# A change to a kernel

A Trainium2 kernel in raw Bass for eight cores. Each change is traced through the code before it is run; then its result is given, and at the end why.

## The reference

~~~python
import jax, jax.numpy as jnp
from jax import lax
import numpy as np
D_MODEL = 2048
BATCH = 4
SEQ = 4096
DEPTH = 1
POOL_WIDTH = D_MODEL // 2
POOL_WINDOWS = (2, 4, 8, 16)
N_POOL_GROUPS = len(POOL_WINDOWS)
POOL_GROUP = POOL_WIDTH // N_POOL_GROUPS
CONV_WIDTH = D_MODEL // 2
CONV_KERNEL = 31
D_FF = ((8 * D_MODEL // 3 + 255) // 256) * 256
N_BRANCHES = 2
IN_WIDTH = POOL_WIDTH + 2 * CONV_WIDTH + N_BRANCHES * D_MODEL
FFN_RESIDUAL_WEIGHT = 0.5
EPS = 1e-6
kernel_name = "gated_pool_conformer_macaron_block"
def rmsnorm(x, g):
    xf = x.astype(jnp.float32)
    y = xf * lax.rsqrt(jnp.mean(xf * xf, axis=-1, keepdims=True) + EPS)
    return (y * g.astype(jnp.float32)).astype(x.dtype)
def layernorm(x, g, b):
    xf = x.astype(jnp.float32)
    mu = jnp.mean(xf, axis=-1, keepdims=True)
    var = jnp.mean(jnp.square(xf - mu), axis=-1, keepdims=True)
    y = (xf - mu) * lax.rsqrt(var + EPS)
    return (y * g.astype(jnp.float32) + b.astype(jnp.float32)).astype(x.dtype)
def swiglu_ffn(h, w_in, w_out):
    gate, up = jnp.split(h @ w_in, 2, axis=-1)
    return (jax.nn.silu(gate) * up) @ w_out
def causal_multiscale_pool(u):
    S = u.shape[1]
    uf = u.astype(jnp.float32)
    cs = jnp.pad(jnp.cumsum(uf, axis=1), ((0, 0), (1, 0), (0, 0)))
    t = jnp.arange(S)
    outs = []
    for g, w in enumerate(POOL_WINDOWS):
        sl = slice(g * POOL_GROUP, (g + 1) * POOL_GROUP)
        lo = jnp.maximum(t + 1 - w, 0)
        window_sum = cs[:, 1:, sl] - jnp.take(cs[:, :, sl], lo, axis=1)
        count = jnp.minimum(t + 1, w).astype(jnp.float32)[None, :, None]
        outs.append(window_sum / count - uf[..., sl])
    return jnp.stack(outs, axis=2).astype(u.dtype)
def causal_depthwise_conv(u, k, b):
    C = u.shape[-1]
    y = lax.conv_general_dilated(
        u, k.reshape(CONV_KERNEL, 1, C).astype(u.dtype),
        window_strides=(1,), padding=[(CONV_KERNEL - 1, 0)],
        dimension_numbers=("NWC", "WIO", "NWC"), feature_group_count=C)
    return y + b
def mixer_block(h, w_in, b_in, pool_w_grp, pool_scale, pool_w_proj,
                conv_dw, conv_b, conv_ln_g, conv_ln_b, conv_w_proj, w_out):
    B, S, _ = h.shape
    z = h @ w_in + b_in
    u_pool = z[..., :POOL_WIDTH]
    u_conv = z[..., POOL_WIDTH:POOL_WIDTH + 2 * CONV_WIDTH]
    g_logits = z[..., POOL_WIDTH + 2 * CONV_WIDTH:]
    pooled = causal_multiscale_pool(u_pool)
    mixed = jnp.einsum("bsgc,gcd->bsgd", pooled, pool_w_grp).reshape(B, S, POOL_WIDTH)
    a = (mixed * pool_scale) @ pool_w_proj
    glu = u_conv[..., :CONV_WIDTH] * jax.nn.sigmoid(u_conv[..., CONV_WIDTH:])
    c = causal_depthwise_conv(glu, conv_dw, conv_b)
    c = jax.nn.silu(layernorm(c, conv_ln_g, conv_ln_b))
    bb = c @ conv_w_proj
    g_a, g_b = jnp.split(g_logits, N_BRANCHES, axis=-1)
    merged = jax.nn.sigmoid(g_a) * a + jax.nn.sigmoid(g_b) * bb
    return merged @ w_out
def setup_inputs(seed: int = 0) -> dict:
    key = jax.random.key(seed)
    ks = jax.random.split(key, 24)
    f32 = jnp.float32
    def nrm(k, shape, fan_in, scale=1.0):
        return (jax.random.normal(k, shape, f32) * (scale * fan_in ** -0.5)).astype(f32)
    def gain(k, shape):
        return (1.0 + 0.02 * jax.random.normal(k, shape, f32)).astype(f32)
    L = DEPTH
    return {
        "x": jax.random.normal(ks[0], (BATCH, SEQ, D_MODEL), f32),
        "ffn1_norm": gain(ks[1], (L, D_MODEL)),
        "ffn1_w_in": nrm(ks[2], (L, D_MODEL, 2 * D_FF), D_MODEL),
        "ffn1_w_out": nrm(ks[3], (L, D_FF, D_MODEL), D_FF),
        "mix_norm": gain(ks[4], (L, D_MODEL)),
        "w_in": nrm(ks[5], (L, D_MODEL, IN_WIDTH), D_MODEL),
        "b_in": (0.02 * jax.random.normal(ks[6], (L, IN_WIDTH), f32)).astype(f32),
        "pool_w_grp": nrm(ks[7], (L, N_POOL_GROUPS, POOL_GROUP, POOL_GROUP), POOL_GROUP),
        "pool_scale": gain(ks[8], (L, POOL_WIDTH)),
        "pool_w_proj": nrm(ks[9], (L, POOL_WIDTH, D_MODEL), POOL_WIDTH),
        "conv_dw": nrm(ks[10], (L, CONV_KERNEL, CONV_WIDTH), CONV_KERNEL),
        "conv_b": (0.02 * jax.random.normal(ks[11], (L, CONV_WIDTH), f32)).astype(f32),
        "conv_ln_g": gain(ks[12], (L, CONV_WIDTH)),
        "conv_ln_b": (0.02 * jax.random.normal(ks[13], (L, CONV_WIDTH), f32)).astype(f32),
        "conv_w_proj": nrm(ks[14], (L, CONV_WIDTH, D_MODEL), CONV_WIDTH),
        "w_out": nrm(ks[15], (L, D_MODEL, D_MODEL), D_MODEL),
        "ffn2_norm": gain(ks[16], (L, D_MODEL)),
        "ffn2_w_in": nrm(ks[17], (L, D_MODEL, 2 * D_FF), D_MODEL),
        "ffn2_w_out": nrm(ks[18], (L, D_FF, D_MODEL), D_FF),
        "final_norm": gain(ks[19], (D_MODEL,)),
    }
def reference(x, ffn1_norm, ffn1_w_in, ffn1_w_out, mix_norm, w_in, b_in,
              pool_w_grp, pool_scale, pool_w_proj, conv_dw, conv_b, conv_ln_g, conv_ln_b,
              conv_w_proj, w_out, ffn2_norm, ffn2_w_in, ffn2_w_out, final_norm):
    for l in range(DEPTH):
        x = x + FFN_RESIDUAL_WEIGHT * swiglu_ffn(rmsnorm(x, ffn1_norm[l]), ffn1_w_in[l], ffn1_w_out[l])
        x = x + mixer_block(rmsnorm(x, mix_norm[l]), w_in[l], b_in[l],
                            pool_w_grp[l], pool_scale[l], pool_w_proj[l],
                            conv_dw[l], conv_b[l], conv_ln_g[l], conv_ln_b[l],
                            conv_w_proj[l], w_out[l])
        x = x + FFN_RESIDUAL_WEIGHT * swiglu_ffn(rmsnorm(x, ffn2_norm[l]), ffn2_w_in[l], ffn2_w_out[l])
    return rmsnorm(x, final_norm)
~~~

## The kernel

This version passes the check below. Parts that the changes do not touch are left out, as marked.

~~~python
from collections import deque
from contextlib import ExitStack
import numpy as np
import concourse.bass as bass
import concourse.mybir as mybir
from concourse.bass_utils import run_bass_kernel_spmd
F32 = mybir.dt.float32
BF16 = mybir.dt.bfloat16
F16 = mybir.dt.float16
AF = mybir.ActivationFunctionType
ALU = mybir.AluOpType
D = 2048
# ... lines 13 to 20 left out
CHUNKS = (7, 7, 8)
CBASE = (0, 14, 28)
POOLW = 1024
CONVW = 1024
# ... lines 25 to 65 left out
class Prog:
# ... lines 67 to 79 left out
    def _deps(self, eng, reads, writes):
        need = {}
        def add(tok):
            if tok is None:
# ... lines 84 to 87 left out
            if need.get(key, 0) < val:
# ... lines 89 to 102 left out
        for key, val in need.items():
            if self.seen[eng].get(key, 0) < val:
# ... lines 105 to 107 left out
    def op(self, eng, fn, reads=(), writes=(), semkey=None, incval=1):
        waits = self._deps(eng, reads, writes)
        key = semkey if semkey is not None else eng
# ... lines 111 to 146 left out
class Weights:
    def __init__(self, P, raw, dr, plan, staged):
# ... lines 149 to 151 left out
        self.after = {}
        self.asked = []
# ... lines 154 to 161 left out
        lo = self.pos + (self.pos % size)
        old = self.ends[self.freed - 1] if self.freed else 0
        return lo + size - old <= 2 * NRAW, lo, size
    def send(self, key):
        name, idx = key
        _, lo, size = self.fits(key)
# ... lines 168 to 174 left out
        if name in self.staged:
            assert self.staged[name][idx].w is not None
            self.P.op(SP, lambda e: e.dma_start(out=dst, in_=src), reads=[self.staged[name][idx]], writes=bufs,
                      semkey=self.semk[SP][h], incval=16)
        else:
            self.P.op(POOL, lambda e: e.dma_start(out=dst, in_=src), reads=self.after.get(len(self.units), ()),
                      writes=bufs, semkey=self.semk[POOL][h], incval=16)
        self.units.append(Unit(dst, bufs))
    def pump(self):
        if self.plan is None:
# ... lines 185 to 187 left out
    def get(self, name, idx):
        n = len(self.asked)
        self.asked.append((name, idx))
        if self.plan is None:
            self.send((name, idx))
        else:
            assert self.plan[n] == (name, idx)
            self.pump()
            assert len(self.units) > n
        return self.units[n]
    def release(self, k=1):
        self.freed += k
        self.pump()
def emit_program(nc, st, dr, plan):
    P = Prog(nc, st)
# ... lines 203 to 219 left out
    def view(lo, shape, dt):
        n = int(np.prod(shape))
        sz = 4 if dt is F32 else 2
        ap = BIG[:, lo // 4:(lo + n * sz) // 4]
        if dt is not F32:
# ... lines 225 to 234 left out
    HA, HB, HC = Half(), Half(), Half()
    HA.i, HA.T, HA.w, HA.np, HA.off = 0, TA, TA // 4, 2, HALO
    HB.i, HB.T, HB.w, HB.np, HB.off = 1, TB, TB // 2, 1, 0
    HC.i, HC.T, HC.w, HC.np, HC.off = 0, TB, TB // 2, 1, 0
    FG = ((0, 2), (2, 4), (4, 6), (6, 7))
    class Forms:
        def __init__(self, name, lo, w, np_):
            self.w = w
            v = view(lo, (8, np_, 7 * w), BF16).rearrange("p k n (f w) -> p k n f w", w=w)
            self.v = [v[:, :, p] for p in range(np_)]
            self.b = [[[region(f"{name}{p}_{k}_{g}", lo + ((k * np_ + p) * 7 + a) * w * 2, (z - a) * w * 2)
                        for g, (a, z) in enumerate(FG)] for k in range(8)] for p in range(np_)]
# ... lines 247 to 250 left out
    HFA = Forms("HFA", XA0, HA.w, 2)
    HIA = Forms("HIA", YA0, HA.w, 2)
    FX = Forms("FX", XB0, HB.w, 1)
    FY = Forms("FY", YB0, HB.w, 1)
# ... lines 255 to 263 left out
    UTA = [Tile4(f"uta{i}", UTA0 + i * 16 * HA.w, HA.w) for i in range(8)]
    UTB = [Tile4(f"utb{i}", UTB0 + i * 16 * HB.w, HB.w) for i in range(4)]
    XTA = [Tile4(f"xta{i}", XA0 + 33792 + i * 16 * HA.w, HA.w) for i in range(4)]
    XTX = [Tile4(f"xtx{i}", XB0 + i * 8192, HB.w) for i in range(7)]
    XTY = Tile4("xty", YB0 + 49152, HB.w)
# ... lines 269 to 280 left out
    THA = Temp("tha", THA0, HA.w)
    THB = Temp("thb", THB0, HB.w)
    class Row:
        def __init__(self, name, lo, n, dt=F32, m=1):
            sz = 4 if dt is F32 else 2
# ... lines 286 to 318 left out
        lo = (XB0 + 33792, YB0)[S]
        mx.MX = view(lo, (8, TB), BF16)
        mx.b_MX = [region(f"mx{S}_{j}", lo + j * TB * 2, TB * 2) for j in range(8)]
        lo = (XB0 + 33792 + 16384, YB0 + 49152)[S]
        mx.PLD = view(lo, (2, TB), BF16)
        mx.b_P = [region(f"pld{S}_{j}", lo + j * TB * 2, TB * 2) for j in range(2)]
        lo = (XB0 + 32768, YB0 + 7168)[S]
        mx.CN = view(lo, (8, TB), BF16)
        mx.b_CN = [region(f"cn{S}_{j}", lo + j * TB * 2, TB * 2) for j in range(8)]
        lo = (XB0, YB0 + 7168 + 16384)[S]
# ... lines 329 to 332 left out
    for n, (p, k) in enumerate((p, k) for p in range(2) for k in range(7 + (p == 0))):
        lo = YA0 + 4224 * n if n < 14 else THA0 + 4 * HA.w
# ... lines 335 to 339 left out
    for a in range(n):
        lo, hi, _ = marks[order[a]]
        for c in range(a + 1, n):
            l2, h2, b2 = marks[order[c]]
            if l2 >= hi:
# ... lines 345 to 350 left out
    W = Weights(P, raw, dr, plan, b_stage)
# ... lines 352 to 371 left out
    state = {"bank": 0, "tmp": 0, "stg": 0, "pe": 0.0, "dve": 0.0, "ut": 0, "mix": 0, "set": 0, "bg": 0.0, "slow": 0.0, "gate": "bg", "begun": False, "ffn": False, "cg2": False}
# ... lines 373 to 383 left out
    def nbank(hold=False):
        i = state["bank"]
        while i in held:
            i = (i + 1) % NBANK
        state["bank"] = (i + 1) % NBANK
# ... lines 389 to 391 left out
    def rot(key, lst):
        i = state[key] % len(lst)
        state[key] += 1
# ... lines 395 to 397 left out
    def vec(cost, fn, reads, writes):
        state["dve"] = max(state["dve"], state["pe"] - 3.0) + cost
# ... lines 400 to 415 left out
    def run_bg():
        while state["dve"] <= state["pe"]:
            for q, gate in ((bg, "bg"), (slow, "slow")):
                if q and state[gate] <= state["pe"]:
                    state["gate"] = gate
# ... lines 421 to 436 left out
    def later(us, fn):
        timed.append((state["pe"] + us, fn))
        timed.sort(key=lambda x: x[0])
    def idle(us):
        state[state["gate"]] = max(state["dve"], state["pe"]) + us
    def run_timed(key=None):
        while timed and (timed[0][0] <= state["pe"] or key in pending):
# ... lines 444 to 454 left out
    def mms(bank, w, pairs, reads, start, stop):
        run_timed()
        d = banks[bank][:, 0:w]
        def fn(e):
            ins = None
            last = len(pairs) - 1
            for i, (a, r) in enumerate(pairs):
                ins = e.matmul(d, a, r, start=(start and i == 0), stop=(stop and i == last), skip_group_check=True)
            return ins
        P.op(PE, fn, reads=reads, writes=[b_bank[bank]])
        state["pe"] += len(pairs) * (w / 2400.0 + 0.0025)
    def bk(bank, w):
        return banks[bank][:, 0:w]
    def ones_sum(rhs, rbufs, bank, w, start, stop):
        P.op(PE, lambda e: e.matmul(bk(bank, w), ONES[:], rhs, start=start, stop=stop),
             reads=rbufs + [b_ONES], writes=[b_bank[bank]])
        state["pe"] += 4 * w / 2400.0
# ... lines 472 to 487 left out
    def stats_later(h, T, us, then=None):
        pending.add(h)
        def fin():
            all_stats(h, T)
            pending.discard(h)
            if then is not None:
# ... lines 494 to 497 left out
    def make_sums(ws, sm, nk, part):
        L = nk * 128
        rq = ws.ap.rearrange("p (q l) -> p q l", q=4)
        rb = ws.bufs
        if part == 0:
            vt(c2(L), sm.d[:, 0:L], rq[:, 0, :], rq[:, 3, :], ALU.add, rb, [sm.b[2]])
        elif part == 1:
# ... lines 505 to 507 left out
    def arm(forms, ws):
        for B in (1, 2, 5, 6):
            mms(B, forms.w, [(ws.ap[:, 0:128], forms.rhs(3, 0, 0))], ws.bufs + [forms.buf(3, 0, 0)], True, True)
    def seven(ws, sm, nk, forms, tiles, nxt, mid=None, first=None, ahead=None):
        L = nk * 128
        w = forms.w
        rawv = ws.ap.rearrange("p (q l) -> p q l", q=4)
        for p in range(len(tiles)):
            lo = 4 * state["set"]
            state["set"] ^= 1
# ... lines 518 to 520 left out
            for step, ((kind, a), f) in enumerate(PRODUCTS):
                if kind == "raw":
                    A, rb = rawv[:, a, :], ws.bufs
                elif kind == "rs":
                    A, rb = sm.rs[:, a, :], sm.b[0:1]
                elif kind == "es":
# ... lines 527 to 533 left out
                cuts = () if first is None or p > 0 and len(first) == 1 else first
                if step == 0:
# ... lines 536 to 538 left out
                    begun = state["begun"]
                    state["begun"] = False
                    if ahead is not None and p == 0:
# ... lines 542 to 546 left out
                        state["begun"] = True
# ... lines 548 to 553 left out
                elif step == 1:
                    act(t[:, 0, :], bk(U, w), AF.Copy, [b_bank[U]], [tb[0]])
                elif step == 2:
# ... lines 557 to 559 left out
                elif step == 4:
# ... lines 561 to 563 left out
                elif step == 6:
# ... lines 565 to 569 left out
                if mid is not None:
                    mid(step, p)
                if nxt is not None and p == len(tiles) - 1 and step in (2, 4, 6):
# ... lines 573 to 576 left out
    def make_forms(forms, k, p, th=None):
        v, b = forms.v[p], forms.b[p][k]
        w = forms.w
        s = v[:, k, 0:2, :]
        x, bx = (v[:, k, 4:6, :], b[2]) if th is None else (th.t, th.b)
        vt(c2(2 * w), v[:, k, 2:4, :], x[:, ::-1, :], s, ALU.subtract, [b[0], bx], [b[1]])
        vt(c2(w), v[:, k, 6, :], v[:, k, 0, :], v[:, k, 1, :], ALU.add, [b[0]], [b[3]])
        vt(c2(2 * w), v[:, k, 4:6, :], s, x, ALU.add, [b[0], bx], [b[2]])
    def late_all():
        while late:
            late.popleft()()
    class Ffn:
        def __init__(self, nm, h, hf, hid, src, dst, un=False):
            self.un = un
            self.hold = {}
            win, self.h, self.hf, self.hid = nm + "_w_in", h, hf, hid
            self.src, self.dst = src, dst
            A = h is HA
            self.sm = SMA if A else SMB
            self.th = THA if A else THB
            self.ut = UTA if A else UTB
            self.n = 0
            self.sets = []
            for c, np_ in enumerate(CHUNKS):
                for i in range(np_):
                    for gu in range(2):
                        self.sets.append((win, 2 * (CBASE[c] // 2 + i) + gu, 8))
                for m in range(8):
                    self.sets.append((nm + "_o16", c * 8 + m, np_))
            self.slot = {}
            self.stop = None
            self.follow = None
            self.first = None
        def fetch(self, n):
            if n < len(self.sets) and n not in self.slot:
                name, idx, nk = self.sets[n]
                self.slot[n] = W.get(name, idx)
        def next_sums(self, part):
            n = self.n + 1
            if n == len(self.sets) and self.follow is not None:
                self.follow.sums(part)
            if n >= len(self.sets) or n == self.stop:
                return
            self.fetch(n)
            make_sums(self.slot[n], self.sm, self.sets[n][2], part)
        def sums(self, part):
            n = self.n
            self.fetch(n)
            make_sums(self.slot[n], self.sm, self.sets[n][2], part)
        def first_sums(self):
            for part in range(3):
                self.sums(part)
        def run_set(self, forms, tiles, mid=None, first=None, ahead=False):
            n = self.n
            if ahead and len(tiles) == 1:
                self.fetch(n + 1)
            unit = self.slot[n + (len(tiles) == 1)] if ahead else None
            seven(self.slot[n], self.sm, self.sets[n][2], forms, tiles, self.next_sums, mid, first, unit)
            self.n += 1
# ... lines 636 to 642 stand in the diff
                self.arm()
            for i in range(lo, CHUNKS[c] if hi is None else hi):
                while c == 0 and i in (2, 3) and len(each) > 8 * h.np * (3 - i):
                    each.popleft()()
                tg = [rot("ut", ut) for _ in range(h.np)]
                wait = {}
                def scale(p, t):
                    rs = RS[h.i][:, p * 2 * w:(p + 1) * 2 * w]
                    vt(c1(4 * w), t.rows(), t.rows(), rs.unsqueeze(1).to_broadcast([128, 2, 2 * w]), ALU.mult,
                       t.b + [b_RS[h.i]], t.b)
                def silu(t):
                    late.append(lambda: act(t.t[:, 1:3, :], t.t[:, 1:3, :], AF.Silu, t.b[1:3], t.b[1:3]))
                    late.append(lambda: act(t.t[:, 0::3, :], t.t[:, 0::3, :], AF.Silu, t.b[0::3], t.b[0::3]))
                def gate_mid(step, p, tg=tg, wait=wait):
                    if step == 6:
                        wait[p] = p in self.hold
                    if step == 6 and not wait[p]:
                        if self.un:
                            scale(p, tg[p])
                        silu(tg[p])
# ... lines 663 to 668 stand in the diff
                    g, u, th = tg[p], tu[p], self.th
                    if part == 0:
                        vs(c1(2 * w), th.t, u.t[:, 1:3, :], 0.5, g.t[:, 1:3, :], ALU.mult, ALU.mult,
                           u.b[1:3] + g.b[1:3], [th.b])
                    else:
                        vs(c1(2 * w), self.hid.v[p][:, i, 0:2, :], u.t[:, 0::3, :], 0.5, g.t[:, 0::3, :],
                           ALU.mult, ALU.mult, u.b[0::3] + g.b[0::3], [self.hid.b[p][i][0]])
                        make_forms(self.hid, i, p, th)
                def up_mid(step, p, tg=tg, product=product, wait=wait):
                    if wait[p]:
                        if step == 6:
                            self.hold.get(p, each).extend(
                                [lambda: None, lambda: scale(p, tg[p]), lambda: None,
                                 lambda: (silu(tg[p]), late_all()), lambda: None, lambda: scale(p, tg[p]),
                                 lambda: product(p, 0), lambda: product(p, 1)])
                    elif step == 3 and self.un:
                        scale(p, tg[p])
                    elif step == 4 or step == 6:
                        product(p, step // 2 - 2)
                self.run_set(self.hf, tu, up_mid)
                stage()
            while len(to_stage) % 8:
                stage()
            late_all()
        def xrows(self, nm, m, p):
# ... lines 694 to 714 stand in the diff
                cts, after = g, 0
            def load_x(m, p):
# ... lines 717 to 722 stand in the diff
                    dma(ap, t.rows(), t.b, db, t.sem)
# ... lines 724 to 731 stand in the diff
                def plus_x(p, m=m, tc=tc, xm=xm):
                    t, x = tc[p], xm[p]
                    vt(c1(4 * w), t.rows(), t.rows(), x.rows(), ALU.add, t.b + x.b, t.b)
                def fin(p, m=m, tc=tc, xm=xm):
                    t, x = tc[p], xm[p]
                    work = [lambda: square(p, 0, m, t, x)]
                    if un is not None:
                        more = [lambda a=a: gain(p, a, m, t) for a in range(2)]
                        work = work + more if m < 7 else more + work
                    late4.extend(work)
                def gain(p, a, m, t):
                    k = m + 8 * a
                    H, b_H = ((HPA, b_HPA), (HPB, b_HPB))[h.i]
                    act(H[:, k, p * 2 * w:(p + 1) * 2 * w], t.rows()[:, a, :], AF.Copy,
                        t.b[2 * a:2 * a + 2] + [b_CST], [b_H[k]], scale=cst(un + k))
                def square(p, early, m, t, x):
                    qs, order = (slice(1, 3), slice(None, None, -1)) if early else (slice(0, 4, 3), slice(None))
                    bt, bx = t.b[qs], x.b[qs]
                    act(x.t[:, qs, :], t.t[:, qs, :], AF.Square, bt, bx)
                    rs = RS[h.i][:, p * 2 * w:(p + 1) * 2 * w].rearrange("q (n w) -> q n w", w=w)[:, order, :]
                    if m == 0 and early:
                        vec(c2(2 * w), lambda e: e.tensor_copy(out=rs, in_=x.t[:, qs, :]), bx, [b_RS[h.i]])
                    elif m < 7 or early or homes is None:
                        vt(c1(2 * w), rs, rs, x.t[:, qs, :], ALU.add, bx + [b_RS[h.i]], [b_RS[h.i]])
                def mid(step, p, fin=fin, plus_x=plus_x, m=m, tc=tc, xm=xm):
                    if full and step == 3 and p == np_ - 1 and m < 7:
                        for q in range(np_):
                            load_x(m + 1, q)
                    if step == 4 and xts:
                        plus_x(p)
                        if plus and m < 7:
                            load_x(m + 1, p)
                    if step == 5 and full:
                        late4.append(lambda: square(p, 1, m, tc[p], xm[p]))
                    if step == 6:
                        if full:
                            fin(p)
                        if homes is None:
                            put(m, p, tc[p])
                self.run_set(self.hid, tc, mid, [(0, np_n - 1)] if m == 0 else None, m == 0)
            for q in (late, late4):
                while q:
                    q.popleft()()
            state["ut"] = after * np_
    def norm_forms(forms, k, p, rows, rbufs, cg, h):
        w = forms.w
        t0 = p * 2 * w
        th = THA if forms is HFA else THB
        v, b = forms.v[p], forms.b[p][k]
        for kk, half, out, ob in ((0, 0, v[:, k, 0, :], b[0]), (1, 1, v[:, k, 1, :], b[0]),
                                  (0, 1, th.t[:, 0, :], th.b), (1, 0, th.t[:, 1, :], th.b)):
            vs(c1(w), out, rows[kk][:, half * w:(half + 1) * w], cst(cg + k + 8 * kk),
               RS[h][:, t0 + half * w:t0 + (half + 1) * w], ALU.mult, ALU.mult,
               rbufs + [b_RS[h], b_CST], [ob])
        make_forms(forms, k, p, th)
    def pair_rows(nm, h, k):
        return dr[nm + "AB"[h]].rearrange("q (a m) t -> q a m t", a=2)[:, :, k, :]
    def pair_load(nm, h, k, tiles):
        r = tiles[k % 2]
        dma(r.t, pair_rows(nm, h, k), [b_D[nm][h][k + 8 * a][p] for a in range(2) for p in range(2)], [r.b], r.sem)
    def prep_stats(nm, h):
        def use(k):
            r = ROWP[k % 2]
            act(r.t, r.t, AF.Square, [r.b], [r.b])
            for a in range(2):
                rs, x = RS[h][:, 0:TB], r.t[:, a, :]
                if k == 0 and a == 0:
                    vec(c2(TB), lambda e, x=x, rs=rs: e.tensor_copy(out=rs, in_=x), [r.b], [b_RS[h]])
                else:
                    vt(c1(TB), rs, rs, x, ALU.add, [r.b, b_RS[h]], [b_RS[h]])
        for k in range(10):
            def step(k=k):
                if k >= 2:
                    use(k - 2)
                if k < 8:
                    pair_load(nm, h, k, ROWP)
                idle(8.0)
            bg.append(step)
        bg.append(lambda: idle(6.0))
        bg.append(lambda: all_stats(h, TB))
    def prep_forms(nm, h, cg, forms, tiles=None, pace=0.0):
        tiles = tiles or ROWP
        for k in range(10):
            def step(k=k):
                if k >= 2:
                    r = tiles[(k - 2) % 2]
                    norm_forms(forms, k - 2, 0, [r.t[:, 0, :], r.t[:, 1, :]], [r.b], cg, h)
                if k < 8:
                    pair_load(nm, h, k, tiles)
                idle(4.0 if k < 2 and not pace else pace)
            bg.append(step)
    LNV = ((CG.t[:, 0:TB], CG.b, CG.sem), (CC.t, CC.b, CC.sem))
    def conv_bg(S):
        cur = {}
        def load(j):
            t = CG2[S] if state["ffn"] and cur.get(j - 1) is CG else CG
            cur[j] = t
            state["cg2"] = max(state["cg2"], t is not CG)
            bufs = [b_GD[0][j]] + ([b_GD[1][j]] if S else [])
            if S == 0:
                dma(t.t, dr["GD0"][j], bufs, [t.b], t.sem)
            else:
                dma(t.t[:, 0:HALO], dr["GD0"][j][:, TB:TA], bufs, [t.b], t.sem)
                dma(t.t[:, HALO:HALO + TB], dr["GD1"][j], bufs, [t.b], t.sem)
        def tap(j, t):
# ... lines 837 to 841 left out
            if t == 6 and j < 7 and state["ffn"]:
# ... lines 843 to 866 left out
        def leave(g):
            if g is not CG:
                state["cg2"] = False
        def square_add(c, cb, sq, sb_):
# ... lines 871 to 877 left out
            def first():
                add(mu, b_RS[S], c, cb)
                idle(2.0)
            def second():
                act(sq, c, AF.Square, [cb], [sb_])
# ... lines 883 to 921 left out
        def last():
# ... lines 923 to 925 left out
        return ready, last
    def ln_bg(S):
# ... lines 928 to 945 left out
        def steps(j):
# ... lines 947 to 951 left out
            todo.appendleft(lambda: after(j))
            idle(3.0)
        def after(j):
# ... lines 955 to 965 left out
    def proj(ws, m, h, hb, t0, w, nk=NKD, kw=128):
        bank = nbank()
        mms(bank, w, [(ws.ap[:, k * kw + m * 128:k * kw + (m + 1) * 128], h[:, k, t0:t0 + w]) for k in range(nk)],
            ws.bufs + list(hb[0:nk]), True, True)
        return bank
    def ntmp():
        return rot("tmp", TMPS[state["mix"]])
# ... lines 973 to 976 left out
    def sig(bank, w, S, t0, c, un, out=None, ob=None):
        src, sbf = mul_rs(bank, w, S, t0) if un else (bk(bank, w), b_bank[bank])
        if out is None and un:
            out, ob = src, sbf
        elif out is None:
# ... lines 982 to 985 left out
    def mix_a(S, un, F, hook=None):
        state["mix"] = S + 1
# ... lines 988 to 996 left out
        for j in range(8):
# ... lines 998 to 1000 left out
            def gate(bank, s, j=j, ts=ts):
                t0, w = gs[s]
                ts[s] = sig(bank, w, S, t0, C_BIN + 16 + j, un)
            def value(bank, s, j=j, go=go, ts=ts):
                t0, w = gs[s]
                src, sbf = mul_rs(bank, w, S, t0) if un else (bk(bank, w), b_bank[bank])
# ... lines 1007 to 1009 left out
            for unit, fn in (((POOLW + CONVW) // 128 + j, gate), (POOLW // 128 + j, value)):
                ws = W.get("w_in", unit)
                first = j == 0 and fn is gate
                bks = [nbank(True) for _ in gs] if first else []
                for s in range(len(bks)):
                    t0, w = gs[s]
                    mms(bks[s], w, [(ws.ap[:, k * 128:(k + 1) * 128], H[:, k, t0:t0 + w]) for k in early],
                        ws.bufs + [b_H[k] for k in early], True, False)
                for s in range(len(gs)):
                    t0, w = gs[s]
                    if first:
                        bank = bks[s]
                        held.discard(bank)
                        mms(bank, w, [(ws.ap[:, k * 128:(k + 1) * 128], H[:, k, t0:t0 + w]) for k in (7, 15)],
                            ws.bufs + [b_H[7], b_H[15]], False, True)
                    else:
                        bank = proj(ws, 0, H, b_H, t0, w)
                    evac(S, bank, lambda fn=fn, bank=bank, s=s: fn(bank, s))
                    run_bg()
                W.release()
            if deferred:
                run_timed(S)
            dma(dr[f"GD{S}"][j], go.t[:, lo:lo + T], [go.b], [b_GD[S][j]], go.sem)
            conv_ready(j)
        def pool_items(gi, m):
            w = 2 << gi
            src = UU
            for step in range(gi + 1):
                sh = 1 << step
                dst = PT[step % 2]
                a = 2 * sh - 1
                paced.append(lambda src=src, dst=dst, sh=sh, a=a: vt(
                    c1(HALO + TB), dst.t[:, a:HALO + TB], src.t[:, a:HALO + TB], src.t[:, a - sh:HALO + TB - sh],
                    ALU.add, [src.b], [dst.b]))
                src = dst
            lo = 16 if S == 0 else 0
            if S == 0:
                paced.append(lambda src=src: vt(
                    0.2, src.t[:, 32:48], src.t[:, 32:48], CST[:, C_INVC + gi * 16:C_INVC + (gi + 1) * 16], ALU.mult,
                    [src.b, b_CST], [src.b]))
                paced.append(lambda src=src: vt(
                    0.2, mx.PLD[:, m, 0:16], src.t[:, 32:48], UU.t[:, 32:48], ALU.subtract, [src.b, UU.b], [mx.b_P[m]]))
            paced.append(lambda src=src: vs(
                c1(TB), mx.PLD[:, m, lo:TB], src.t[:, HALO + lo:HALO + TB], 1.0 / w, UU.t[:, HALO + lo:HALO + TB],
                ALU.mult, ALU.subtract, [src.b, UU.b], [mx.b_P[m]]))
        def pace(n):
            while paced and n:
                paced.popleft()()
                n -= 1
        def u_block(b, m):
            j = 2 * b + m
            wu = W.get("w_in", j)
            lo = 0 if S == 0 else HALO
            if S == 1:
                act(UU.t[:, 16:32], UH[:, j, :], AF.Copy, [b_UH[j]], [UU.b])
                P.op(POOL, lambda e: e.memset(UU.t[:, 0:16], 0.0), writes=[UU.b])
            for t0, w in gs:
                bank = proj(wu, 0, H, b_H, t0, w)
                src, sbf = mul_rs(bank, w, S, t0) if un else (bk(bank, w), b_bank[bank])
                act(UU.t[:, lo + t0:lo + t0 + w], src, AF.Identity, [sbf, b_CST], [UU.b], bias=cst(C_BIN + j))
                run_bg()
            W.release()
            if S == 0:
                act(UH[:, j, :], UU.t[:, TA - 16:TA], AF.Copy, [UU.b], [b_UH[j]])
                vec(0.2, lambda e: e.tensor_scalar(out=UU.t[:, 0:HALO], in0=UU.t[:, 0:HALO], scalar1=cst(C_MASK),
                                                   scalar2=None, op0=ALU.mult), [UU.b, b_CST], [UU.b])
            pool_items(b, m)
        def store(st_, nm, bufs, j):
            dma(dr[nm][S, j], st_.t, [st_.b], [bufs[S][j]], st_.sem)
        def gate_m(j, left):
            ws = W.get("w_in", (POOLW + 2 * CONVW + D) // 128 + j)
            st_ = rot("stg", STG)
            for t0, r0 in rg:
                bank = proj(ws, 0, H, b_H, t0, 512)
                sig(bank, 512, S, t0, C_BIN + 40 + j, un, st_.t[:, r0:r0 + 512], st_.b)
                pace((len(paced) + left - 1) // left)
                left -= 1
# ... lines 1087 to 1107 stand in the diff
        for cb in range(8):
            gates = {}
            for j in (2 * cb, 2 * cb + 1):
                wg = W.get("w_in", (POOLW + 2 * CONVW) // 128 + j)
                for t0, r0 in rg:
                    bank = proj(wg, 0, H, b_H, t0, 512)
# ... lines 1114 to 1119 stand in the diff
            for m in range(2):
                j = 2 * cb + m
                st_ = rot("stg", STG)
                for t0, r0 in rg:
                    bank = proj(wp, m, mx.MX, mx.b_MX, r0, 512, 8, 256)
                    g, gb = gates[j, r0]
                    vt(c1(512), st_.t[:, r0:r0 + 512], bk(bank, 512), g, ALU.mult, [b_bank[bank], gb], [st_.b])
                    run_bg()
                store(st_, "MD", b_MD, j)
            W.release()
        return conv_last
    def load_cn():
        mx = MXS[1]
        for q in range(4):
            dma(mx.CN[:, 2 * q:2 * q + 2, :], dr["CN"][:, 2 * q:2 * q + 2, :], b_CND[2 * q:2 * q + 2],
                mx.b_CN[2 * q:2 * q + 2], s_cn[q])
    def mix_b(S):
        state["mix"] = 0
        mx = MXS[S]
        off = (HALO, 0)[S]
        x1 = dr["X1" + "AB"[S]]
        def staged(j):
            out = []
            for q, (nm, bufs) in enumerate((("SD", b_SD), ("MD", b_MD))):
                t = STGB[(2 * j + q) % 6]
                dma(t.t, dr[nm][S, j], [bufs[S][j]], [t.b], t.sem)
                out.append(t)
            return out
        live = {j: staged(j) for j in range(2)}
        for cb in range(8):
            ws = W.get("conv_w_proj", cb)
            for m in range(2):
                j = 2 * cb + m
                if j + 2 < NKD:
                    live[j + 2] = staged(j + 2)
                sg, ma = live.pop(j)
                for s in range(2):
                    sl = slice(s * 512, (s + 1) * 512)
                    bank = proj(ws, m, mx.CN, mx.b_CN, s * 512, 512, 8, 256)
                    t = ntmp()
                    vt(c1(512), t.t, bk(bank, 512), sg.t[:, sl], ALU.mult, [b_bank[bank], sg.b], [t.b])
                    vt(c1(512), mx.MG[:, j, sl], t.t, ma.t[:, sl], ALU.add, [t.b, ma.b], [mx.b_MG[j][s]])
                    run_bg()
            W.release()
        def load(j):
            t = MR[j % 4]
            dma(t.t, x1[:, j, off:off + TB], b_D["X1"][S][j], [t.b], t.sem)
            return t
        rows = {j: load(j) for j in range(2)}
        for j in range(NKD):
            ws = W.get("w_out", j)
            if j + 2 < NKD:
                rows[j + 2] = load(j + 2)
            r = rows.pop(j)
            bks = [nbank(True) for _ in range(2)]
            cuts = [(0, NKD - 2), (NKD - 2, NKD)] if j == 0 else [(0, NKD)]
            for lo, hi in cuts:
                for s in range(2):
                    sl = slice(s * 512, (s + 1) * 512)
                    mms(bks[s], 512, [(ws.ap[:, k * 128:(k + 1) * 128], mx.MG[:, k, sl]) for k in range(lo, hi)],
                        ws.bufs + [mx.b_MG[k][s] for k in range(lo, hi)], lo == 0, hi == NKD)
                    if hi < NKD:
# ... lines 1182 to 1185 left out
            W.release()
# ... lines 1187 to 1239 left out
    for p in range(2):
        for k in range(8):
            src = pair_rows("x", 0, k)[:, :, p * 528:(p + 1) * 528]
            if X0[p, k] is None:
# ... lines 1244 to 1249 left out
    F = Ffn("ffn1", HA, HFA, HIA, "x", "X1", un=True)
    W.after = {1: b_X0[0, 6], 2: b_X0[1, 4]}
    F.fetch(0)
    def start_forms(p, k):
        w = HA.w
# ... lines 1255 to 1266 left out
        else:
            vt(c1(528), rs, rs, x, ALU.add, [b, b_RS[0]], [b_RS[0]])
    for k in range(8):
        start_forms(0, k)
    F.first_sums()
    start_forms(1, 0)
    F.first = [(k, k + 1) for k in range(7)]
    each.extend([lambda k=k: start_forms(1, k) for k in range(1, 8)])
    F.hold = {0: [], 1: []}
    def known(p, then=()):
        sum_up(0, [(p * 528 + s * 264, 264) for s in range(2)])
        held_back = F.hold.pop(p)
        n = max(len(then), len(held_back) + 4)
        a = list(then) + [lambda: None] * (n - len(then))
        b = [lambda: None] * 4 + held_back + [lambda: None] * (n - 4 - len(held_back))
        each.extendleft([lambda x=x, y=y: (x(), y()) for x, y in zip(a, b)][::-1])
    squares = [[lambda k=k, a=a, p=p: start_square(p, k, a) for k in range(8) for a in range(2)] for p in range(2)]
    gap = [lambda: None] * 4
    each.extend(squares[0] + gap)
    each.append(lambda: known(0, squares[1] + gap))
    each.append(lambda: known(1))
    state["pe"] = state["dve"]
    for c in range(3):
        F.chunk_in(c)
        F.chunk_out(c, un=C_N2)
    stats_later(0, TA, 4.0)
    prep_stats("x", 1)
    prep_forms("x", 1, C_N1, FY)
    F = Ffn("ffn1", HB, FY, FX, "x", "X1")
    conv_last = mix_a(0, True, F)
    flush(bg)
    inline[0] = state["ffn"] = True
    conv_last()
    for c in range(3):
        state["ffn"] = c < 2
        F.chunk_in(c)
        F.chunk_out(c, un=C_N2)
    flush(bg)
    stats_later(1, TB, 10.0)
    ln_bg(0)
    def between():
        need_cn(0)
        mix_b(0)
        stats_later(0, TB, 30.0, lambda: prep_forms("X2", 0, C_N3, FX))
    F = Ffn("ffn2", HC, FX, FY, "X2", "X2")
    conv_last = mix_a(1, True, F, between)
    flush(bg)
    inline[1] = state["ffn"] = True
    conv_last()
    ln_bg(1)
    for c in range(2):
        F.chunk_in(c)
        F.chunk_out(c)
    need_cn(1)
    load_cn()
    F.stop = F.n + 2
    F.chunk_in(2, 0, 1)
    mix_b(1)
# ... lines 1325 to 1341 stand in the diff
    flush(bg)
    last = UTB[1 + 7 % 3]
    halves = [(slice(0, 512), 0, Buf("rs0")), (slice(512, 1024), 3, Buf("rs1"))]
    bks = [nbank(True) for _ in halves]
    for (sl, q, _), bank in zip(halves, bks):
        ones_sum(RS[1][:, sl], [b_RS[1]], bank, 512, True, False)
    for (sl, q, _), bank in zip(halves, bks):
        ones_sum(last.t[:, q, :], [last.b[q]], bank, 512, False, True)
    for (sl, q, b), bank in zip(halves, bks):
        act(RS[1][:, sl], bk(bank, 512), AF.Sqrt, [b_bank[bank], b_CST], [b], bias=cst(C_EPS))
        vec(512 * 6 / 960.0, lambda e, sl=sl: e.reciprocal(out=RS[1][:, sl], in_=RS[1][:, sl]), [b], [b])
    b_half = [b for _, _, b in halves]
    for m in range(8):
        for a in range(2):
            t = homes[m]
            rows, bt = t.rows()[:, a, :], t.b[2 * a:2 * a + 2]
            k = m + 8 * a
            vs(c1(TB), rows, rows, cst(C_NF + k), RS[1][:, 0:TB], ALU.mult, ALU.mult, bt + b_half + [b_CST], bt)
            dma(dr["outB"][:, k, :], rows, bt, b_D["out"][1][k], t.sem)
    P.wait_for(SP, [b for h in b_D["out"] for row in h for b in row])
    if plan is not None:
        P.emit_all()
    return W.asked
SHAPES = {
    "ffn1_w_in": (44, 4096), "ffn2_w_in": (44, 4096), "w_in": (INW // 128, 2048), "w_out": (16, 2048),
    "pool_w_grp": (4, 512), "pool_w_proj": (8, 2048), "conv_w_proj": (8, 2048),
}
def build_nc(plan):
    nc = bass.Bass("TRN2", target_bir_lowering=False)
    dr = {}
    def din(name, shape):
        dr[name] = nc.dram_tensor(name, list(shape), F32, kind="ExternalInput").ap()
    def dint(name, shape, dt=F32):
        dr[name] = nc.dram_tensor(name, list(shape), dt, kind="Internal").ap()
    din("xA", (128, NKD, TA))
    din("xB", (128, NKD, TB))
    din("cst", (128, NCST))
    for nm, (n, c) in SHAPES.items():
        din(nm, (n, 128, c))
    for nm in ("ffn1_w_out", "ffn2_w_out"):
        parts = []
        for c, np_ in enumerate(CHUNKS):
            din(f"{nm}{c}", (8, 128, 4 * np_ * 128))
            parts += [dr[f"{nm}{c}"][m] for m in range(8)]
        dr[nm] = parts
        dr[nm[0:4] + "_o16"] = []
        for c, np_ in enumerate(CHUNKS):
            t = nc.dram_tensor(f"{nm[0:4]}_o16_{c}", [8, 128, 4 * np_ * 128], F16, kind="Internal").ap()
            dr[nm[0:4] + "_o16"] += [t[m] for m in range(8)]
    dint("X1A", (128, NKD, TA))
    dint("X1B", (128, NKD, TB))
    dint("X2A", (128, NKD, TB))
    dint("X2B", (128, NKD, TB))
    dint("GD0", (8, 128, TA))
    dint("GD1", (8, 128, TB))
    dint("CD", (2, 8, 128, TB))
    dint("CN", (128, 8, TB), BF16)
    for nm in ("SD", "MD"):
        dint(nm, (2, NKD, 128, TB), BF16)
    for h in "AB":
        dr["out" + h] = nc.dram_tensor("out" + h, [128, NKD, TB], F32, kind="ExternalOutput").ap()
    with ExitStack() as st:
        asked = emit_program(nc, st, dr, plan)
    return nc, asked
def pack_consts(inp, hf):
    c = np.zeros((128, NCST), np.float32)
# ... lines 1408 to 1423 left out
    for gi in range(4):
        w = 2 << gi
        for t in range(16):
            c[:, C_INVC + gi * 16 + t] = 1.0 / (w if hf else min(t + 1, w))
    return c
def quads(w, kpairs, mpairs):
# ... lines 1430 to 1432 left out
    out = np.empty((len(mpairs), 128, 4, len(kpairs), 128), np.float32)
# ... lines 1434 to 1437 left out
def make_in_maps(inp):
    x = np.asarray(inp["x"], np.float32)
    shared = {}
    half = [(k, k + HK) for k in range(HK)]
    for nm in ("ffn1", "ffn2"):
        win = np.asarray(inp[nm + "_w_in"], np.float32).reshape(D, 2 * DFF)
        wout = np.asarray(inp[nm + "_w_out"], np.float32).reshape(DFF, D)
        mp = []
        for c, np_ in enumerate(CHUNKS):
            jp = [(CBASE[c] + i, CBASE[c] + np_ + i) for i in range(np_)]
# ... lines 1448 to 1451 left out
    def plain(w, K, M, n):
        w = np.asarray(w, np.float32).reshape(K // 128, 128, M // n, n)
        return np.ascontiguousarray(w.transpose(2, 1, 0, 3)).reshape(M // n, 128, -1)
# ... lines 1455 to 1458 left out
    g = np.asarray(inp["pool_w_grp"], np.float32).reshape(4, 2, 128, 256)
    shared["pool_w_grp"] = np.ascontiguousarray(g.transpose(0, 2, 1, 3)).reshape(4, 128, 512)
    small = {k: np.asarray(v, np.float32) for k, v in inp.items()
# ... lines 1462 to 1465 left out
    for c in range(8):
# ... lines 1467 to 1469 left out
        halo = x[b, t0 - HALO:t0, :] if hf else np.zeros((HALO, D), np.float32)
        xs = np.concatenate([halo, xs]).reshape(HALO + 2 * TB, NKD, 128).transpose(2, 1, 0)
        m = {"xA": np.ascontiguousarray(xs[:, :, 0:TA]), "xB": np.ascontiguousarray(xs[:, :, TA:]), "cst": csts[hf]}
# ... lines 1473 to 1476 left out
def unpack(res, c):
    hf = c % 2
    y = np.concatenate([res[n].transpose(2, 1, 0).reshape(TB, D) for n in OUTS])
    return y, slice(hf * 2 * TB, (hf + 1) * 2 * TB)
_NC_CACHE = {}
def kernel(**inputs):
# ... lines 1483 to 1488 left out
    out = np.empty((BATCH, SEQ, D), np.float32)
# ... lines 1490 to 1493 left out
~~~

## The check

Each version is built for the chip and then run in the instruction-level simulator with its race detector on. The run must end, and the outputs must be finite and agree with the reference within bounds. A version can fail by a data race, a semaphore race, a deadlock, NaN or inf, wrong values, a read of memory that it has not written, or a refusal by the build. The simulator fills memory that was never written with NaN and refuses most reads of bytes that still belong to an earlier tile.

## Change 1, to the kernel above

~~~diff
--- before.py
+++ after.py
@@ -636,7 +636,7 @@
             W.release()
         def arm(self):
             arm(self.hf, self.slot[self.n])
-        def chunk_in(self, c, lo=0, hi=None):
+        def chunk_in(self, c, lo=0, hi=None, homes=None, stats=True):
             h, ut = self.h, self.ut
             w = h.w
             if c == 0:
@@ -663,6 +663,8 @@
                 self.run_set(self.hf, tg, gate_mid, self.first)
                 self.first = None
                 tu = [rot("ut", ut) for _ in range(h.np)]
+                if i == CHUNKS[c] - 1:
+                    self.before_out(c, homes, stats)
                 while i == 7 and state["cg2"]:
                     slow.popleft()()
                 def product(p, part, i=i, tg=tg, tu=tu):
@@ -694,21 +696,19 @@
             h = self.h
             d = dr[nm + "AB"[h.i]].rearrange("q (a m) t -> q a m t", a=2)
             return d[:, :, m, p * 2 * h.w:(p + 1) * 2 * h.w], [b_D[nm][h.i][m + 8 * a][p] for a in range(2)]
-        def chunk_out(self, c, un=None, homes=None, stats=True):
-            h, ut = self.h, self.ut
-            w, np_ = h.w, h.np
+        def before_out(self, c, homes=None, stats=True):
+            h, ut, np_ = self.h, self.ut, self.h.np
             full = c == len(CHUNKS) - 1 and stats
             plus = c == 0 and self.src != self.dst
-            np_n = CHUNKS[c]
             g = [ut[i * np_:(i + 1) * np_] for i in range(4)]
             xts, cts = [], [g[i] for i in (2, 3, 0, 1)]
             after = 2
             if homes is not None:
-                cts, xts = [[t] for t in homes], [[t] for t in ut[1:4]]
+                cts, xts = [[t] for t in homes], g[1:4]
             elif full and h is HA:
-                xts, cts = [XTA[0:2], XTA[2:4], g[3]], g[0:3]
+                xts, cts = [g[1], XTA[0:2], XTA[2:4]], [g[0], g[2], g[3]]
             elif full:
-                xts, cts = [[XTY], g[3]], g[0:3]
+                xts, cts = [g[1], [XTY]], [g[0], g[2], g[3]]
             elif plus:
                 xts, cts, after = [g[3]], [g[2], g[0], g[1]], 1
             elif c == 2:
@@ -717,6 +717,14 @@
                 t = xts[m % len(xts)][p]
                 ap, db = self.xrows(self.src if plus else self.dst, m, p)
                 dma(t.rows(), ap, db, t.b, t.sem)
+            for p in range(np_ if xts else 0):
+                load_x(0, p)
+            self.out = full, plus, cts, xts, after, load_x
+        def chunk_out(self, c, un=None, homes=None):
+            h, ut = self.h, self.ut
+            w, np_ = h.w, h.np
+            np_n = CHUNKS[c]
+            full, plus, cts, xts, after, load_x = self.out
             def put(m, p, t):
                 ap, db = self.xrows(self.dst, m, p)
                 if full or plus:
@@ -724,8 +732,6 @@
                 else:
                     P.op(POOL, lambda e: e.dma_start(out=ap, in_=t.rows(), accum_op=ALU.add),
                          reads=t.b, writes=db, semkey=t.sem2, incval=16)
-            for p in range(np_ if xts else 0):
-                load_x(0, p)
             for m in range(8):
                 tc = cts[m % len(cts)]
                 xm = xts[m % len(xts)] if xts else None
@@ -1087,21 +1093,23 @@
                 run_bg()
             W.release()
             store(st_, "SD", b_SD, j)
-        def grp(gi, ws):
+        def grp(gi):
+            ws = W.get("pool_w_grp", gi)
             for m in range(2):
                 j = 2 * gi + m
                 for _, r0 in rg:
                     bank = proj(ws, m, mx.PLD, mx.b_P, r0, 512, 2, 256)
                     act(mx.MX[:, j, r0:r0 + 512], bk(bank, 512), AF.Copy, [b_bank[bank], b_CST], [mx.b_MX[j]],
                         scale=cst(C_PSC + j))
+            W.release()
             run_bg()
         for b in range(4):
             for m in range(2):
                 u_block(b, m)
+                if m == 0 and b > 0:
+                    grp(b - 1)
                 for q in range(2):
                     gate_m(4 * b + 2 * m + q, 4 - 2 * q)
-            grp(b, W.get("pool_w_grp", b))
-            W.release()
         if hook is not None:
             hook()
             state["mix"] = S + 1
@@ -1114,6 +1122,8 @@
                     gates[j, r0] = sig(bank, 512, S, t0, C_BIN + 24 + j, un)
                     run_bg()
                 W.release()
+            if cb == 0:
+                grp(3)
             wp = W.get("pool_w_proj", cb)
             if cb == 7:
                 F.first_sums()
@@ -1325,17 +1335,17 @@
     stats_later(1, TB, 30.0)
     F.first_sums()
     F.arm()
-    F.chunk_in(2, 1)
+    F.chunk_in(2, 1, stats=False)
     run_timed(1)
     prep_forms("X2", 1, C_N3, FX, ROWX, 5.0)
     F.follow = Ffn("ffn2", HB, FX, FY, "X2", "X2")
-    F.chunk_out(2, stats=False)
+    F.chunk_out(2)
     flush(bg)
     final_bg(0)
     F = F.follow
     for c in range(3):
-        F.chunk_in(c)
         homes = XTX + [UTB[0]] if c == 2 else None
+        F.chunk_in(c, homes=homes)
         if c == 2:
             act(CNT.t[:, 0:1], cst(C_EPS), AF.Sqrt, [b_CST], [CNT.b])
         F.chunk_out(c, homes=homes)
~~~

### Trace

1. The diff, hunk by hunk.
   - `chunk_in` gains `homes` and `stats`.
   - At `i == CHUNKS[c] - 1`, after `tu` is rotated in, it calls `before_out`.
   - The start of `chunk_out` becomes `before_out`: the tile lists change order, and `load_x(0, p)` is issued there. The choice is kept in `self.out`.
   - The opening load disappears from `chunk_out`.
   - `grp` fetches and releases its own `pool_w_grp` unit. It runs after `u_block(b, 0)` of the next group, and `grp(3)` runs in `cb == 0`. This touches `mx.PLD`, `mx.MX`, PSUM banks from `nbank` and the weight ring.
   - The callers pass `stats` and `homes` to `chunk_in`.

2. Which `ut` groups are in use when `before_out` runs? Each pair `i` takes `tg` (np tiles) and then `tu` (np tiles) through `rot("ut", ut)`. UTA has 8 tiles with np 2 and UTB has 4 tiles with np 1, so both have four groups g0..g3 and each `i` takes two. `chunk_out` ends with `state["ut"] = after * np_`.

3. Chunk 0 of ffn1 on HA starts at group 0. For i = 0 it takes g0, g1; i = 1 takes g2, g3; i = 5 takes g2, g3; i = 6 (last) takes g0, g1. `plus` holds (src "x", dst "X1"), so `xts = [g[3]]` and the early load goes to g3. The tile g3 was `tu` of i = 5, whose products are already emitted and are tracked by its buffers. The last up set writes g0 and g1 only, so g3 keeps its x row until m = 0. This early load closes. `after` is 1.

4. Chunk 1 starts at g1. At i = 6 it holds tg = g1, tu = g2. It is neither full, plus nor c == 2, so `xts = []` and nothing is loaded. `after` stays 2.

5. Chunk 2 on HA starts at group 2 (tile 4). For i = 0: tg = g2, tu = g3. For i = 1: tg = g0, tu = g1. For i = 3 and 5: the same as i = 1. For i = 7, the last: the counter is 4 + 28 = 32, 32 mod 8 = 0, so tg = tiles 0,1 = g0 and tu = tiles 2,3 = g1.

6. What does `before_out` load there? `stats` defaults to True and c == 2, so `full` is True. With `h is HA`, `xts, cts = [g[1], XTA[0:2], XTA[2:4]], [g[0], g[2], g[3]]`. `load_x(0, p)` picks `t = xts[0][p] = g[1][p]`, the same tile as `tu[p]` of i = 7.

7. Does the load survive until it is used? The call stands after the gate set and before `self.run_set(self.hf, tu, up_mid)`. That run evacuates into its tiles, as in `act(t[:, 0, :], bk(U, w), AF.Copy, [b_bank[U]], [tb[0]])`, and `product` then reads `u.t[:, 1:3, :]` and `u.t[:, 0::3, :]`, all four quarters, as the up projection. So all four quarters hold up values by step 6. The x row that the DMA brought is overwritten, and `_deps` orders the DMA before these writes through the tile's buffers, so this is not a race.

8. Is row m = 0 loaded again? The diff removes `for p in range(np_ if xts else 0): load_x(0, p)` from `chunk_out`. Inside it, `if full and step == 3 and p == np_ - 1 and m < 7` loads m + 1, so row 1 onwards. Row 0 has no second load. At m = 0, step 4, `plus_x` adds `x.rows()` from `xm[p] = g[1][p]`, which holds the up projection of the last pair, to the output tile. `put` stores the result as X1 rows 0 and 8 with a plain write, and `square` and `gain` use it as well.

9. Does the same happen on the other passes? ffn1 on HB: chunk 2 again starts at group 2, i = 7 has tu = UTB[1] = g[1], and `xts = [g[1], [XTY]]`. It is the same fault. ffn2 on HB with `homes`: `xts = g[1:4]`, so row 0 goes to g[1] too, the current tu. The HC pass has `stats=False`, so `full` is False, `elif c == 2` gives `xts = []`, and nothing is loaded.

10. Could XTY or XTA be loaded while the forms that they overlap are live? XTY sits at YB0 + 49152 inside FY (8 * 7 * 512 * 2 = 57344 bytes), and XTA lies inside HFA. Both are loaded for m = 1 or later, inside `chunk_out`, after the last up set has been emitted. That closes.

11. The moved `grp`: does `u_block(b, 0)` overwrite PLD of group b - 1 first? It only appends the group-b writes to `paced`. The printed `pace` calls are in `gate_m`, which follows `grp(b - 1)`. The items of b - 1, m = 1 are drained by pacing with left = 4, 3, 2, 1. UU is rewritten by `u_block`, but its old readers were emitted before. Group b - 1 is therefore intact at its matmuls.

12. `grp(3)` in mix 1 now runs after the hook, so PLD at YB0 + 49152..53248 must survive `between`. `mix_b(0)` writes MG at XB0, and CN of S = 0 lies at XB0 + 32768. The homes of STGB, MR and the temporaries are left out, so this cannot be settled from the printed lines. MX is complete before the first `pool_w_proj` matmul because `grp(3)` precedes it.

13. Weight ring: in `cb == 0` both gate units are released, then `grp` gets and releases, then `wp` is fetched. The fetch and release order stays first in, first out, and `plan` is made from the same order. No block arises here.

14. Weighing: steps 5 to 8 hold on every schedule. Two of the 16 feature blocks of the residual take finite up-projection values in place of x, once per full pass. These are of the order of x itself, so the error is large. The accesses are ordered and the memory is written, so no race, NaN or illegal read is expected to come first. The forecast is finite but wrong outputs.

Verdict before the run: it gives wrong values (chance of passing: 4 in 100).

### Result

The version gave wrong values.

~~~text
output 0 (4, 4096, 2048): relative error 5.244e-01 (under 2e-2 is asked for); farthest at (2, 3516, 38): 2.6031835079193115 for -4.01746129989624
~~~

## Trying a fix

Steps 6 to 9 found this fault. The farthest point, position 3516 and feature 38, lies in feature block 0 of a second half-pass, where `g[1]` gave up values for x. Row 0 can go to `g[3]`, whose last products belong to pair 6, in all three lists.

~~~diff
--- before.py
+++ after.py
@@ -705,9 +705,9 @@
             after = 2
             if homes is not None:
-                cts, xts = [[t] for t in homes], g[1:4]
+                cts, xts = [[t] for t in homes], g[3:0:-1]
             elif full and h is HA:
-                xts, cts = [g[1], XTA[0:2], XTA[2:4]], [g[0], g[2], g[3]]
+                xts, cts = [g[3], XTA[0:2], XTA[2:4]], g[0:3]
             elif full:
-                xts, cts = [g[1], [XTY]], [g[0], g[2], g[3]]
+                xts, cts = [g[3], [XTY]], g[0:3]
             elif plus:
                 xts, cts, after = [g[3]], [g[2], g[0], g[1]], 1
~~~

In each full pass pair 7 uses g0 and g1, so `g[3]` keeps row 0 until `plus_x`, and no output tile takes it. With `homes`, the reversed list keeps `UTB[2]` at index 1, as `last = UTB[1 + 7 % 3]` requires for row 7. The lists add no memory. The remaining risk is `grp(3)` after the hook: a left-out tile of `mix_b(0)` could overlap `mx.PLD`, which the first fault would have hidden. Chance of passing: 82 in 100.

The patched version passed the check.

The pass confirms the patch as a whole: with `g[3]` as the first x tile, row 0 outlives the last up set. It cures the fault and gives up nothing of the change; the early load and the moved `grp` calls stay. The three list edits were run together, so none is proven alone. The risk of `grp(3)` after the hook did not show in this check. The patched version was not run on a chip.

## Why change 1 failed

The deciding rule comes from the code: a tile loaded early must not be an output of a set that is emitted between the load and its use. Before the change the lists could put the up tile of the last pair first, as `ut[1:4]` did, because `chunk_out` issued the load after the up set and its products. The program order itself is wrong, so a chip would compute wrong values too (not run).

The trace in hindsight. Steps 5 to 8 decided it, and step 9 extended it correctly to the other full passes. Step 12 rested on left-out lines: the homes of `STGB` and `MR` are not printed, and "`mix_b(0)` writes MG at XB0" follows a printed `lo` whose use is left out. Step 7 rested partly on left-out lines of `_deps`. The patched version keeps the moved `grp` calls and passes in the simulator, so the doubt in step 12 is answered for that check only.

To carry over. When a prefetch is moved ahead of a compute set, work out by the rotation counter which tiles that set still writes, and which tiles its products still read, for each caller and start offset, and check that the prefetch target is none of them.
